# A change to a kernel

A Trainium2 kernel in raw Bass. Each change is traced through the code before it is run; then its result is given, and at the end why.

## The inputs

From the reference program:

~~~python
D_MODEL = 1024
BATCH = 1
SEQ = 512
DEPTH = 2
GRID_W = 64
CTX_LEN = 256
D_MIX = D_MODEL
MLSTM_HEADS = 4
MLSTM_WIDTH = D_MIX // 2
MLSTM_HD = MLSTM_WIDTH // MLSTM_HEADS
MLSTM_CHUNK = 64
SHORT_CONV = 3
N_GATES = 4 * MLSTM_HEADS
FOURIER_HEADS = 4
FOURIER_WIDTH = D_MIX // 4
FOURIER_HD = FOURIER_WIDTH // FOURIER_HEADS
CONV_WIDTH = D_MIX - MLSTM_WIDTH - FOURIER_WIDTH
CONV_K = 31
D_FF = 4 * D_MODEL
Q_OFF = 0
K_OFF = MLSTM_WIDTH
V_OFF = 2 * MLSTM_WIDTH
O_OFF = 3 * MLSTM_WIDTH
G_OFF = 4 * MLSTM_WIDTH
MLSTM_COLS = 4 * MLSTM_WIDTH + N_GATES
F_OFF = MLSTM_COLS
C_OFF = F_OFF + FOURIER_WIDTH
P_IN = C_OFF + 2 * CONV_WIDTH
EPS = 1e-6
POS_BASE = 10000.0
DEPTH_2 = 1
HEAD_DIM = 64
NSA_HEADS = 8
NSA_KV_HEADS = 2
NSA_GROUP = NSA_HEADS // NSA_KV_HEADS
NSA_WIDTH = NSA_HEADS * HEAD_DIM
KV_WIDTH = NSA_KV_HEADS * HEAD_DIM
N_BRANCH = 3
CMP_LEN = 32
CMP_STRIDE = 16
SEL_BLOCK = 64
SEL_TOPK = 16
WINDOW = 512
FORCE_SCORE = 1e4
POOL_WINDOWS = (2, 4, 8, 16)
def setup_inputs(seed=0):
    out = dict(first_inputs(seed))
    for name, value in second_inputs(seed + 1).items():
        if name != "x":
            out[name + "_2"] = value
    return out
def setup_inputs(seed=0):
    import zlib
    import numpy as np
    out = dict(_drawn_inputs(seed))
    spreads = {}
    factors = {'b_conv_ln': 2.997, 'cmp_pos_k_2': 2.774}
    for name, (base, spread) in spreads.items():
        noise = np.random.default_rng([zlib.crc32(name.encode()), seed]).standard_normal(out[name].shape)
        drawn = base * np.exp(spread * noise) if base else spread * noise
        out[name] = __import__('jax').numpy.asarray(drawn.astype(out[name].dtype))
    for name, factor in factors.items():
        out[name] = (out[name] * factor).astype(out[name].dtype)
    return out
~~~

## The kernel

This version passes the check below. Parts that the changes do not touch are left out, as marked.

~~~python
from contextlib import ExitStack
import numpy as np
import concourse.bass as bass
from concourse import mybir
F32 = mybir.dt.float32
F32R = mybir.dt.float32r
I32 = mybir.dt.int32
ALU = mybir.AluOpType
ACT = mybir.ActivationFunctionType
AXX = mybir.AxisListType.X
P = 128
D = 1024
KC = D // P
TX, TC = 512, 256
T = TX + TC
# ... lines 16 to 18 left out
HD = 128
# ... lines 20 to 23 left out
NCMP = (TX - 32) // 16 + 1
SCALE = 64 ** -0.5
UNITS = [("nsa", c, g, tb) for c in range(4) for tb in range(4) for g in range(2)]
UNITS += [("mem", c, g, tb) for c in range(2) for tb in range(4) for g in range(2)]
PAD = CONV_K // 2
BIG = 1e30
TINY = float(np.finfo(np.float32).tiny)
# ... lines 31 to 38 left out
    at, n = {}, 0
# ... lines 40 to 44 left out
        at[name] = n
# ... lines 46 to 57 left out
        part = np.floor(rest * 2.0 ** bits) / 2.0 ** bits
# ... lines 59 to 64 left out
SLOT = 4096
UNIT = KC * P
RAWS, SPLITS = 4, 3
# ... lines 68 to 72 left out
    at, n = {}, 0
    for name, k in CONSTS:
        at[name] = (n, k)
# ... lines 76 to 80 left out
        self.sem, self.made = sem, 0
class Worker:
    def __init__(self, step):
        self.step, self.seen, self.last = step, {}, None
    def up(self, signal=None):
        signal = signal or self.step
        signal.made += 1
        self.last = (signal.sem, signal.made)
        return signal.sem, 1
    def own(self):
        return self.last
    def next(self, signal, n=1):
        self.seen[signal] = self.seen.get(signal, 0) + n
        return signal.sem, self.seen[signal]
def pt_layout():
    at, n = {}, 0
    for d in range(2):
        for s in range(6):
            for group in ((0, 1, 2, 3), (4, 5)):
                for tb in group:
                    if s >= 4 and tb < 4:
                        seen = True
                    elif (s >= 4) != (tb >= 4):
                        seen = False
                    else:
                        seen = tb >= s if d == 0 else tb <= s
# ... lines 107 to 113 left out
def pt_blocks(both):
    out = []
    for s in (4, 5, 0, 1, 2, 3):
        for d in range(2):
            first = 0 if d == 1 or s >= 4 else s
            lo, hi = (0, TX) if s >= 4 else ((s * P, TX) if d == 0 else (0, (s + 1) * P))
            out.append((s, d, lo, hi, 0, pt_at(d, s, first)))
    for j in range(2 if both else 0):
        for d in range(2):
            lo, hi = (j * P, TC) if d == 0 else (0, (j + 1) * P)
            out.append((4 + j, d, lo, hi, TX, pt_at(d, 4 + j, 4 if d == 1 else 4 + j)))
    return out
def build(nc, a):
    with ExitStack() as ctx:
        def sb(name, shape, dt=F32):
            return ctx.enter_context(nc.sbuf_tensor(name, shape, dt))
        def signal(name):
            return Signal(ctx.enter_context(nc.semaphore(name)))
        X = sb("X", [P, KC, T])
# ... lines 133 to 141 left out
        small = sb("small", [P, 96])
        with nc.sbuf_tensor("H", [P, KC * T], F32) as H, nc.sbuf_tensor("R", [P, 21528], F32) as R, \
                nc.sbuf_tensor("ring", [P, SLOTS * SLOT], F32) as ring, nc.sbuf_tensor("tmp", [P, 2 * T], F32) as tmp:
# ... lines 145 to 149 left out
        psum = ctx.enter_context(nc.psum_tensor("psum", [P, 8, 512], F32))
        def part(buf, at, *shape):
            n = int(np.prod(shape))
            v = buf[:, at:at + n]
            if len(shape) == 2:
                return v.rearrange("p (a b) -> p a b", a=shape[0])
            if len(shape) == 3:
                return v.rearrange("p (a b c) -> p a b c", a=shape[0], b=shape[1])
            if len(shape) == 4:
                return v.rearrange("p (a b c d) -> p a b c d", a=shape[0], b=shape[1], c=shape[2])
            return v
        def rounded_part(name, at, *shape):
            first = max(a for n, a in rounded if n == name and a <= at)
            return part(rounded[name, first], at - first, *shape)
        Hc = part(H, 0, KC, T)
        acol2 = part(R, 20760, 72)
        Q = O = part(R, 0, 4, T)
        K = part(R, 3072, 4, T)
        V = part(R, 6144, 6, 4, 129)
        M2 = part(R, 9240, 4, T)
        ROWS = part(R, 12312, 4, T)
        FZ = part(R, 15384, 2, T)
        PT = part(R, 12312, PT_SIZE)
        HS = part(R, 17688, 6, 4, 128)
        UPAD = part(R, 17688, 2, 828)
        CV = part(R, 19344, 2, T)
        FA = part(R, 17688, 6, 2, 2, 128)
# ... lines 177 to 180 left out
        W_HI_R = [rounded_part("ring", at, KC, P) for at in hi_at]
        W_LO_R = [rounded_part("ring", at + UNIT, KC, P) for at in hi_at]
        HID_HI_R = rounded_part("R", 0, KC, T)
        HID_LO, HID_LO_R = part(R, KC * T, KC, T), rounded_part("R", KC * T, KC, T)
        H_HI_R = rounded_part("H", 0, KC, T)
        low_at = [("R", 18456 + k * T) for k in range(4)] + [("tmp", k * T) for k in range(2)]
        low_at += [("ring", SLOT + 2 * SPLITS * UNIT + k * T) for k in range(2)]
        H_LO = [part({"R": R, "tmp": tmp, "ring": ring}[name], at, T) for name, at in low_at]
        H_LO_R = [rounded_part(name, at, T) for name, at in low_at]
        ACC = part(R, 12312, KC, T)
        GR = part(tmp, 0, 2, T)
        Q2, KS, KW = part(R, 0, 4, TX), part(R, 2048, TX), part(R, 2560, TX)
        KRAW, VRAW = part(R, 3072, TX), part(R, 3584, TX)
        VS, VW = part(R, 4096, 4, P), part(R, 4608, 4, P)
        ZN, VP, ZP = part(R, 5120, 4, TX), part(R, 7168, 2, TX), part(R, 8192, 2, TX)
        QM, ZM = part(R, 9216, 2, TX), part(R, 10240, 2, TX)
        MK, MV = part(R, 11264, 2, TC), part(R, 11776, 2, TC)
# ... lines 198 to 209 stand in the diff
            return con[:, at:at + n]
        def col(name, i=0, layer=None, n=1):
            at = COL[name if layer is None else (name, layer)] + i
            return cols[:, at:at + n]
        ident, ones, ones64, rope_turn = (const(n) for n in ("ident", "ones", "ones64", "rope_turn"))
        eps = const("eps")
        pe_step, dve_step, act_step = signal("pe_step"), signal("dve_step"), signal("act_step")
        pe_tile_for = {"dve": signal("pe_tile_for_dve"), "act": signal("pe_tile_for_act")}
        dve_bank_free, act_bank_free = signal("dve_bank_free"), signal("act_bank_free")
        bank_free = {"dve": dve_bank_free, "act": act_bank_free}
        dve_ready_pe, act_ready_pe = signal("dve_ready_for_pe"), signal("act_ready_for_pe")
        dve_ready_act, act_ready_dve = signal("dve_ready_for_act"), signal("act_ready_for_dve")
# ... lines 222 to 227 stand in the diff
        s_x = ctx.enter_context(nc.semaphore("x_loaded"))
        s_pos = ctx.enter_context(nc.semaphore("grid_loaded"))
        s_rows = ctx.enter_context(nc.semaphore("gate_rows_moved"))
        s_mem = ctx.enter_context(nc.semaphore("mem_loaded"))
        s_tok = ctx.enter_context(nc.semaphore("positions_loaded"))
        s_out = ctx.enter_context(nc.semaphore("out_stored"))
# ... lines 234 to 240 stand in the diff
        units = []
# ... lines 242 to 260 stand in the diff
            return sq if d == 1 else rs
        @block.tensor
        def _(pe):
            w = Worker(pe_step)
            norm_reads = [0]
            def panel(src, kc, width):
                n = len(panels)
                panels.append([src, kc, width, None])
                pe.wait_ge(slot_loaded[n % SLOTS], 16 * (n // SLOTS + 1))
# ... lines 270 to 285 stand in the diff
                    pe.wait_ge(act_norm_read.sem, norm_reads[0])
                pe.wait_ge(*w.next(act_ready_pe))
                for i, (c0, n) in enumerate(streams):
                    mm = pe.matmul(psum[:, 6 + i, 0:n], ones, Hc[:, k, c0:c0 + n], start=k == 0, stop=k == chunks - 1)
                    if k == chunks - 1:
                        mm.then_inc(*w.up(pe_norm_sum))
# ... lines 292 to 295 left out
            def project(wt, chunk, streams, src, order, reader, wait_each=None):
                for i, (c0, n) in enumerate(streams):
                    b = tile(reader)
                    for k in order:
                        if wait_each and i == 0:
                            pe.wait_ge(*w.next(wait_each))
                        mm = pe.matmul(b[:, 0:n], wt[:, k, chunk * P:chunk * P + P], src(k)[:, c0:c0 + n],
                                       start=k == order[0], stop=k == order[-1])
                    mm.then_inc(*w.up(pe_tile_for[reader]))
            def project_split(src, streams, upper, lower, reader, wait_each=None):
                n = len(units)
                pe.wait_ge(*w.next(pool_ready_pe))
                hi, lo = W_HI_R[n % SPLITS], W_LO_R[n % SPLITS]
                for i, (c0, n) in enumerate(streams):
                    b = tile(reader)
                    for k in range(KC):
# ... lines 312 to 314 left out
                        pe.matmul(b[:, 0:n], hi[:, k, :], up, start=k == 0, stop=False)
                        pe.matmul(b[:, 0:n], hi[:, k, :], low, start=False, stop=False)
                        mm = pe.matmul(b[:, 0:n], lo[:, k, :], up, start=False, stop=k == KC - 1)
                    mm.then_inc(*w.up(pe_tile_for[reader]))
# ... lines 319 to 326 left out
            def ada(layer, panels_of):
                for n in panels_of:
                    wt = panel(a["w_ada"][layer, :, n * 512:(n + 1) * 512], KC, 512)
# ... lines 330 to 342 left out
            def layer_program(layer):
# ... lines 344 to 346 left out
                nb = 6 if both else 4
# ... lines 348 to 355 left out
                wt = win("conv")
# ... lines 357 to 359 left out
                wt = win("gates")
# ... lines 361 to 373 left out
                for name, some in (("k", all_streams), ("q", streams)):
                    wt = win(name)
# ... lines 376 to 389 left out
                wt = win("v")
# ... lines 391 to 427 left out
                for hd in range(HEADS):
# ... lines 429 to 449 left out
                    for d in range(2):
                        for g in ((0, 1, 2), (3, 4, 5)) if both else ((0, 1, 2), (3,)):
                            b = tile("dve")
                            for i, tb in enumerate(g):
                                keys = [s for s in (4, 5, 0, 1, 2, 3) if pt_at(d, s, tb) is not None]
# ... lines 455 to 469 left out
                for half in range(2):
                    wt = panel(a["w_out"][layer, :, half * 512:(half + 1) * 512], KC, 512)
# ... lines 472 to 511 left out
            for k in range(KC):
                pe.wait_ge(*w.next(act_ready_pe))
                if k == 0:
                    pe.wait_ge(act_norm_read.sem, norm_reads[0])
                mm = pe.matmul(psum[:, 6, 0:TC], ones, Hc[:, k, 0:TC], start=k == 0, stop=k == KC - 1)
            mm.then_inc(*w.up(pe_norm_sum))
            norm_reads[0] += 1
            pe.wait_ge(*w.next(dve_ready_pe, KC))
            wt = panel(a["w_mem_kv_2"][0], KC, 512)
            for m in range(2):
                project(wt, m, [(0, TC)], lambda k: MEM[:, k, :], list(range(KC)), "act")
            by_token(wt, range(2), 256, 256, lambda k: MEM[:, k, :], "act")
# ... lines 524 to 527 left out
            for i, (c0, n) in enumerate(PANELS2):
                wt = panel(a["w_in_2"][0, :, c0:c0 + n], KC, n)
                for m in range({1: 3, 2: 1}.get(i, 4)):
                    project(wt, m, [X_COLS], h, list(range(KC)), "act", dve_ready_pe if i == m == 0 else None)
                if i == 1:
                    by_token(wt, range(4), 384, 128, h, "act")
                if i == 2:
                    by_token(wt, range(4), 128, 152, h, "act")
                panel_done()
            for i, win in enumerate((KWIN, VWIN)):
                pe.wait_ge(*w.next(dve_ready_pe))
                wt = part(panel_raw(a["w_cmp1"][i], SLOT), 0, 32, P)
                b = tile("act")
                for j in range(32):
                    mm = pe.matmul(b[:, 0:NCMP], wt[:, j, :], win[:, :, j], start=j == 0, stop=j == 31)
                mm.then_inc(*w.up(pe_tile_for["act"]))
                panel_done()
            wt = part(panel_raw(a["w_small"], 512), 0, 4, P)
            pe.wait_ge(*w.next(act_ready_pe))
# ... lines 547 to 553 stand in the diff
                pe.matmul(b[:, 0:TX], wt[:, 2 + c, :], VP[:, c, :], start=True, stop=True).then_inc(*w.up(pe_tile_for["dve"]))
            panel_done()
            for i in range(len(heads) + 1):
                if i < len(heads):
                    pe.wait_ge(*w.next(act_ready_pe))
                    n = heads[i][1]
                    b = tile("act")
                    pe.matmul(b[:, 0:n], ones64, tmp[:, (i % 2) * TX:(i % 2) * TX + n], start=True,
                                        stop=True).then_inc(*w.up(pe_tile_for["act"]))
                if i and heads[i - 1][3]:
                    pe.wait_ge(*w.next(dve_ready_pe))
                    z, n = heads[i - 1][0:2]
# ... lines 566 to 613 stand in the diff
                for m in range(4):
                    project(wt, m, [X_COLS], lambda k: Y[:, k, :], list(range(KC)), "dve")
                panel_done()
        @block.vector
        def _(dve):
            w = Worker(dve_step)
            st = iter(tiles["dve"])
            def tile():
                return psum[:, next(st)]
            def recip_rs(c0, n):
                dve.wait_ge(*w.next(act_ready_dve))
                dve.reciprocal(rs[:, c0:c0 + n], rs[:, c0:c0 + n]).then_inc(*w.up())
            def apply_norm(streams, gslot, dst):
# ... lines 627 to 629 left out
                for k in range(KC):
                    for s, (c0, n) in enumerate(streams):
                        ins = dve.scalar_tensor_tensor(out=dst[:, k, c0:c0 + n], in0=X[:, k, c0:c0 + n],
                                                       scalar=gsc[:, gslot, k, s:s + 1], in1=rs[:, c0:c0 + n],
                                                       op0=ALU.mult, op1=ALU.mult)
                        ins.then_inc(*w.up(dve_ready_act if s == len(streams) - 1 else None))
            def apply_norm_split(streams, layer, gslot, section):
# ... lines 637 to 639 left out
                for k in range(KC + 1):
                    if k < KC:
                        for s, (c0, n) in enumerate(streams):
                            ins = dve.scalar_tensor_tensor(out=H_LO[k][:, c0:c0 + n], in0=X[:, k, c0:c0 + n],
                                                           scalar=gsc[:, gslot, k, s:s + 1], in1=rs[:, c0:c0 + n],
                                                           op0=ALU.mult, op1=ALU.mult)
                            ins.then_inc(*w.up(dve_ready_act if s == len(streams) - 1 else None))
                    if k:
                        dve.wait_ge(*w.next(act_ready_dve))
                        for s, (c0, n) in enumerate(streams):
                            ins = dve.scalar_tensor_tensor(out=H_LO_R[k - 1][:, c0:c0 + n],
# ... lines 651 to 655 left out
            def ada(layer, panels_of):
                for n in panels_of:
                    dve.wait_ge(*w.next(pe_tile_for["dve"]))
                    b = tile()
                    for s in range(2):
                        ins = dve.tensor_tensor(mod[:, layer, 4 * n:4 * n + 4, s],
# ... lines 662 to 685 left out
            def layer_program(layer):
# ... lines 687 to 811 left out
                for hd in range(HEADS):
# ... lines 813 to 839 left out
                    for d in range(2):
                        for g in ((0, 1, 2), (3, 4, 5)) if both else ((0, 1, 2), (3,)):
# ... lines 842 to 854 left out
                            for i, tb in enumerate(g):
                                if d == 0:
                                    ins = dve.tensor_scalar(HS[:, tb, hd, :], bv[:, i, 0:128], den[:, i:i + 1], None,
                                                            ALU.mult)
                                else:
                                    ins = dve.scalar_tensor_tensor(out=HS[:, tb, hd, :], in0=bv[:, i, 0:128],
# ... lines 861 to 910 left out
                for q in range(QUARTERS):
                    for k in range(KC):
                        hi, low = HID_HI_R[:, k, 0:tn], HID_LO[:, k, 0:tn]
# ... lines 914 to 932 left out
            dve.memset(small[:, :], 0.0).then_inc(*w.up())
# ... lines 934 to 936 left out
            for k in range(KC):
                dve.tensor_tensor(X[:, k, 0:TX], X[:, k, 0:TX], Hc[:, k, 0:TX], ALU.add).then_inc(*w.up())
            dve.wait_ge(*w.own())
            dve.sem_inc(*w.up(dve_ready_act))
# ... lines 941 to 945 left out
            dve.sem_inc(*w.up(dve_ready_sp))
            recip_rs(0, TC)
            dve.wait_ge(*w.own())
            for k in range(KC):
                dve.scalar_tensor_tensor(out=MEM[:, k, :], in0=MEM[:, k, :], scalar=col("g_mem_2", k),
                                               in1=rs[:, 0:TC], op0=ALU.mult, op1=ALU.mult).then_inc(*w.up(dve_ready_pe))
            dve.wait_ge(*w.own())
            dve.sem_inc(*w.up(dve_ready_act))
            dve.wait_ge(s_tok, 16)
            kk = POOLT[:, 0, :]
            dve.tensor_scalar(SIN, COS.bitcast(I32), const("rope_freq"), None, ALU.mult).then_inc(*w.up())
            dve.wait_ge(*w.own())
            dve.tensor_scalar(kk, SIN, 1.0 / TWO_PI, ROUND, ALU.mult, ALU.add).then_inc(*w.up())
            dve.wait_ge(*w.own())
            dve.tensor_scalar(kk, kk, ROUND, None, ALU.subtract).then_inc(*w.up())
            for c in TWO_PI_PARTS:
                dve.wait_ge(*w.own())
                dve.scalar_tensor_tensor(out=SIN, in0=kk, scalar=-c, in1=SIN, op0=ALU.mult, op1=ALU.add).then_inc(*w.up())
            dve.wait_ge(*w.own())
            dve.tensor_scalar(SIN, SIN, PI_BELOW, -PI_BELOW, ALU.min, ALU.max).then_inc(*w.up(dve_ready_act))
            dve.wait_ge(*w.next(act_ready_dve))
# ... lines 967 to 974 stand in the diff
                dve.scalar_tensor_tensor(out=Hc[:, k, 0:TX], in0=X[:, k, 0:TX], scalar=col("g_norm_2", k),
                                               in1=rs[:, 0:TX], op0=ALU.mult, op1=ALU.mult).then_inc(*w.up(dve_ready_pe))
            dve.wait_ge(*w.next(act_ready_dve))
            for raw, win, pos in ((KRAW, KWIN, "cmp_pos_k_2"), (VRAW, VWIN, "cmp_pos_v_2")):
                for part_ in range(2):
                    src = raw[:, 16 * part_:16 * part_ + 16 * NCMP].rearrange("p (n j) -> p n j", j=16)
                    dve.tensor_tensor(win[:, :, 16 * part_:16 * part_ + 16], src,
                                            col(pos, 16 * part_, n=16).unsqueeze(1).to_broadcast([P, NCMP, 16]),
                                            ALU.add).then_inc(*w.up())
                dve.wait_ge(*w.own())
                dve.sem_inc(*w.up(dve_ready_pe))
            dve.wait_ge(*w.next(act_ready_dve))
            for c in range(2):
                cur, lo = VP[:, c, :], 0
                where = {0: cur}
                for i, sh in enumerate((1, 2) if c == 0 else (1, 2, 4, 8)):
                    if sh == (2, 8)[c]:
                        where[0], lo = cur, 64
                    nxt = POOLT[:, i % 2, :]
                    dve.wait_ge(*w.own())
                    dve.tensor_tensor(nxt[lo:, sh:TX], cur[lo:, sh:TX], cur[lo:, 0:TX - sh], ALU.add).then_inc(*w.up())
                    dve.tensor_copy(nxt[lo:, 0:sh], cur[lo:, 0:sh]).then_inc(*w.up())
                    cur = nxt
                for lo, res in ((0, where[0]), (64, cur)):
                    r = res[lo:lo + 64, :]
                    dve.wait_ge(*w.own())
                    dve.tensor_tensor(r[:, 0:16], r[:, 0:16], const("pool_first")[lo:lo + 64, 16 * c:16 * c + 16],
                                            ALU.mult).then_inc(*w.up())
                    dve.wait_ge(*w.own())
                    vp = VP[lo:lo + 64, c, :]
                    dve.scalar_tensor_tensor(out=vp, in0=r, scalar=const("pool_inv")[lo:lo + 64, c:c + 1],
                                                   in1=vp, op0=ALU.mult, op1=ALU.subtract).then_inc(*w.up())
                dve.wait_ge(*w.own())
                dve.sem_inc(*w.up(dve_ready_pe))
            for c in range(2):
                dve.wait_ge(*w.next(pe_tile_for["dve"]))
                b = tile()
                dve.scalar_tensor_tensor(out=Y[:, 4 + c, :], in0=b[:, 0:TX], scalar=col("pool_scale_2", c),
                                              in1=ZP[:, c, :], op0=ALU.mult, op1=ALU.mult).then_inc(*w.up(dve_bank_free))
            for i in range(len(heads) + 1):
                if i < len(heads):
                    z, n, gain, _ = heads[i]
                    r = (rs, sq)[i % 2][:, 0:n]
                    dve.wait_ge(*w.next(act_ready_dve))
                    dve.reciprocal(r, r).then_inc(*w.up())
                    dve.wait_ge(*w.own())
                    dve.scalar_tensor_tensor(out=z, in0=z, scalar=col(gain), in1=r, op0=ALU.mult, op1=ALU.mult).then_inc(*w.up())
                    dve.wait_ge(*w.own())
                    dve.sem_inc(*w.up(dve_ready_act))
                    if heads[i][3]:
                        dve.wait_ge(*w.own())
                        dve.sem_inc(*w.up(dve_ready_pe))
                if i and heads[i - 1][3]:
                    z, n, _, sl = heads[i - 1]
                    dve.wait_ge(*w.next(pe_tile_for["dve"]))
                    b = tile()
                    t0, t1 = POOLT[:, 0, 0:n], POOLT[:, 1, 0:n]
                    dve.wait_ge(*w.own())
                    dve.tensor_tensor(t0, z, COS[:, sl], ALU.mult).then_inc(*w.up())
                    dve.tensor_tensor(t1, b[:, 0:n], SIN[:, sl], ALU.mult).then_inc(*w.up(dve_bank_free))
                    dve.wait_ge(*w.own())
# ... lines 1036 to 1082 stand in the diff
                z, k = (ZN, c) if kind == "nsa" else (ZM, 6 + c)
                dve.wait_ge(*w.next(pe_tile_for["dve"]))
# ... lines 1085 to 1098 stand in the diff
                dve.wait_ge(*w.next(pe_tile_for["dve"]))
                b = tile()
                dve.tensor_tensor(X[:, k, 0:TX], b[:, 0:TX], X[:, k, 0:TX], ALU.add).then_inc(*w.up(dve_bank_free))
            dve.wait_ge(*w.own())
            dve.sem_inc(*w.up(dve_ready_sp))
        @block.scalar
        def _(act):
            w = Worker(act_step)
            st = iter(tiles["act"])
            def tile():
                return psum[:, next(st)]
            def squares(src, streams, each=False):
                n = sum(q[1] for q in streams)
                for k in range(KC):
                    if each:
                        act.wait_ge(*w.next(dve_ready_act))
# ... lines 1115 to 1119 left out
            def roots(streams, count):
                for i, (c0, n) in enumerate(streams):
                    act.wait_ge(*w.next(pe_norm_sum))
                    act.activation(rs[:, c0:c0 + n], psum[:, 6 + i, 0:n], ACT.Sqrt, scale=1.0 / count,
                                   bias=eps).then_inc(*w.up(act_norm_read))
                    act.wait_ge(*w.own())
                    act.sem_inc(*w.up(act_ready_dve))
            def ada(panels_of):
                for n in panels_of:
                    act.wait_ge(*w.next(pe_tile_for["act"]))
                    b = tile()
                    act.copy(adarow[:, n % 2, :], b[:, :]).then_inc(*w.up(act_bank_free))
# ... lines 1132 to 1139 left out
            def uppers(streams, layer, section):
                for k in range(KC):
                    act.wait_ge(*w.next(dve_ready_act))
                    for s, (c0, n) in enumerate(streams):
                        m = mod[:, layer, section * 8 + k, s:s + 1]
                        ins = act.activation(H_HI_R[:, k, c0:c0 + n], H_LO[k][:, c0:c0 + n], ACT.Identity,
                                             bias=m)
# ... lines 1147 to 1152 left out
            def layer_program(layer):
# ... lines 1154 to 1184 left out
                act.activation(ROWS[0:4, 1:4:2, :], ROWS[0:4, 1:4:2, :], ACT.Exp,
                               scale=-1.0).then_inc(*w.up(act_ready_dve))
# ... lines 1187 to 1197 left out
                for k in range(2):
                    act.wait_ge(*w.next(dve_ready_act))
                    act.activation(M2[:, 2 + k, 0:tn], M2[:, 2 + k, 0:tn], ACT.Silu,
                                   scale=col("g_conv_ln", k, layer), bias=col("b_conv_ln", k, layer)).then_inc(*w.up())
# ... lines 1202 to 1214 left out
                for hd in range(HEADS):
# ... lines 1216 to 1224 left out
                    for s, d, lo, hi, t0, at in pt_blocks(both):
                        wv = PT[:, at:at + hi - lo]
                        if t0 == 0 and s >= 4:
                            act.activation(wv, g_rows(d)[:, lo:hi], ACT.Exp, scale=-1.0,
                                           bias=av[:, s, d, hd:hd + 1]).then_inc(*w.up(act_ready_dve))
# ... lines 1230 to 1238 left out
                nb = 6 if both else 4
# ... lines 1240 to 1249 left out
                first = mlp_after[layer][1]
# ... lines 1251 to 1301 left out
            def into(dst, func=ACT.Copy, n=TX):
                act.wait_ge(*w.next(pe_tile_for["act"]))
                b = tile()
                act.activation(dst, b[:, 0:n], func).then_inc(*w.up(act_bank_free))
            for c in range(4):
                into(Q2[:, c, :])
            for dst in (KRAW, VRAW, KS):
                into(dst)
            act.wait_ge(*w.own())
            act.sem_inc(*w.up(act_ready_dve))
            for i in range(4):
                into(VS[:, i, :], n=P)
            into(KW)
            for i in range(4):
                act.wait_ge(*w.next(pe_tile_for["act"]))
                b = tile()
                act.copy(VW[:, i, :], b[:, 0:P]).then_inc(*w.up())
                act.activation(GATE[:, i, :], b[:, P:P + 24], ACT.Sigmoid).then_inc(*w.up(act_bank_free))
# ... lines 1320 to 1324 left out
            act.sem_inc(*w.up(act_ready_dve))
# ... lines 1326 to 1329 left out
            for c in range(2):
                into(ZM[:, c, :], ACT.Silu)
            for dst in (HIDK, HIDV):
                into(dst, ACT.Gelu_apprx_tanh, NCMP)
            act.wait_ge(*w.own())
            act.sem_inc(*w.up(act_ready_pe))
# ... lines 1336 to 1342 stand in the diff
                act.activation(tmp[:, (i % 2) * TX:(i % 2) * TX + n], z, ACT.Square).then_inc(*w.up(act_ready_pe))
            head_square(0)
            for i in range(len(heads)):
                if i + 1 < len(heads):
                    head_square(i + 1)
                if i >= 2:
                    act.wait_ge(*w.next(dve_ready_act))
                n = heads[i][1]
                act.wait_ge(*w.next(pe_tile_for["act"]))
                b = tile()
                act.activation((rs, sq)[i % 2][:, 0:n], b[:, 0:n], ACT.Sqrt, bias=eps).then_inc(*w.up(act_bank_free))
# ... lines 1354 to 1384 stand in the diff
            for n in range(len(units)):
                pool.wait_ge(*w.next(act_ready_pool))
                pool.tensor_tensor(W_LO_R[n % SPLITS], RAW[n % RAWS], W_HI_R[n % SPLITS].bitcast(F32),
                                   ALU.subtract).then_inc(*w.up(pool_ready_pe))
        @block.sync
        def _(sp):
# ... lines 1391 to 1397 left out
            def load(n):
                src, kc, width, _ = panels[n]
# ... lines 1400 to 1407 left out
            def load_unit(n):
                if n >= RAWS:
                    sp.wait_ge(pool_ready_pe.sem, n - RAWS + 1)
                sp.dma_start(RAW[n % RAWS], units[n][0].rearrange("(k p) n -> p k n", p=P)).then_inc(raw_loaded[n % RAWS], 16)
            n = 0
            for layer in range(LAYERS):
# ... lines 1414 to 1420 left out
                stop, first = mlp_after[layer]
# ... lines 1422 to 1437 left out
def constants():
# ... lines 1439 to 1441 left out
        at, n = CONST[name]
# ... lines 1443 to 1447 left out
    turn = np.zeros((P, P))
# ... lines 1449 to 1462 left out
    hide = np.zeros((P, 4 * NCMP))
    for tb in range(4):
# ... lines 1465 to 1483 left out
def grid():
    rows = TX // 64
# ... lines 1486 to 1561 left out
~~~

## The check

Each version is built for the chip and then run in the instruction-level simulator with its race detector on. The run must end, and the outputs must be finite and agree with the reference within bounds. A version can fail by a data race, a semaphore race, a deadlock, NaN or inf, wrong values, a read of memory that it has not written, or a refusal by the build. The simulator fills memory that was never written with NaN and refuses most reads of bytes that still belong to an earlier tile.

## Change 1, to the kernel above

~~~diff
--- before.py
+++ after.py
@@ -198,12 +198,14 @@
         MEM = part(R, 12288, KC, TC)
         KWIN, VWIN = part(R, 14336, NCMP, 32), part(R, 15360, NCMP, 32)
         COS, SIN = part(R, 16384, TX), part(R, 16896, TX)
-        PROB = part(R, 17408, 2, 1152)
+        PROB = part(R, 17408, 2, 2, TX)
         GATE = part(R, 19712, 4, 24)
-        KCMP, VCMP = part(R, 19808, NCMP), part(R, 19840, P)
+        KCMP = part(R, 19808, NCMP)
         HIDK, HIDV = part(R, 19968, NCMP), part(R, 20000, NCMP)
         POOLT = part(R, 20032, 2, TX)
-        PROBT = part(R, 12288, 2, 9, P)
+        PROBT = part(R, 12288, 2, 8, P)
+        VCMP, DIAG = part(R, 14336, 4, P), part(R, 15360, 2, 2, P)
+        CMP, CMPT = part(H, 4096, 2, 4, 4, 32), part(H, 5120, 8, P)
         Y = part(H, 0, KC, TX)
         def const(name):
             at, n = CONST[name]
@@ -222,6 +224,7 @@
         dve_ready_sp = signal("dve_ready_for_sp")
         act_ready_pool, pool_ready_pe = signal("act_ready_for_pool"), signal("pool_ready_for_pe")
         raw_loaded = [ctx.enter_context(nc.semaphore(f"raw{i}_loaded")) for i in range(RAWS)]
+        act_scores_read = signal("act_scores_read")
         pe_norm_sum, act_norm_read = signal("pe_norm_sum"), signal("act_norm_read")
         slot_loaded = [ctx.enter_context(nc.semaphore(f"slot{i}_loaded")) for i in range(SLOTS)]
         s_first = ctx.enter_context(nc.semaphore("vectors_loaded"))
@@ -234,7 +237,6 @@
         panels = []
         marks = {}
         tiles = {"dve": [], "act": []}
-        shared = []
         frees = {"dve": 0, "act": 0}
         bank_turn = [(b, None, 0) for b in range(6)]
         rows_after = {}
@@ -242,19 +244,14 @@
         mlp_after = {}
         memory_after = []
         block = ctx.enter_context(nc.Block())
-        def prob_blocks(u):
+        def keys_seen(u):
             kind, _, _, tb = UNITS[u]
-            if kind == "mem":
-                return [P, 2 * P]
-            n = tb + 1
-            return [0] + [P * (1 + i) for i in range(2 * n)]
+            return (TC, 1) if kind == "mem" else ((tb + 1) * P, 2)
         heads = [(MK[:, c, :], TC, "g_k_mem_2", None) for c in range(2)]
         heads += [(Q2[:, c, :], TX, "g_q_nsa_2", slice(0, TX)) for c in range(4)]
         heads += [(KS, TX, "g_k_slc_2", slice(0, TX)), (KW, TX, "g_k_win_2", slice(0, TX))]
         heads += [(QM[:, c, :], TX, "g_q_mem_2", None) for c in range(2)]
         heads += [(KCMP, NCMP, "g_k_cmp_2", slice(31, TX, 16))]
-        def prob_at(u, j, n):
-            return P if UNITS[u][0] == "mem" else (0, P, P + n)[j]
         def Hs_gate(s, n):
             return rs[:, 0:n] if s == 0 else rs[:, TX:TX + n]
         def g_rows(d):
@@ -270,16 +267,13 @@
                 return part(ring, n % SLOTS * SLOT, kc, width)
             def panel_done():
                 panels[-1][3] = w.last
-            def tile(reader, last=None):
-                last = last or reader
-                n, who, count = bank_turn.pop(0)
+            def tile(reader, turn=bank_turn):
+                n, who, count = turn.pop(0)
                 if who:
                     pe.wait_ge(bank_free[who].sem, count)
                 tiles[reader].append(n)
-                if last != reader:
-                    shared.append(n)
-                frees[last] += 1
-                bank_turn.append((n, last, frees[last]))
+                frees[reader] += 1
+                turn.append((n, reader, frees[reader]))
                 return psum[:, n]
             def norm_step(k, streams, chunks):
                 if k == 0 and norm_reads[0]:
@@ -547,7 +541,9 @@
             b = tile("act")
             pe.matmul(b[:, 0:NCMP], wt[:, 0, :], HIDK, start=True, stop=True).then_inc(*w.up(pe_tile_for["act"]))
             b = tile("act")
-            pe.matmul(b[0:NCMP, 0:P], HIDV, wt[:, 1, :], start=True, stop=True).then_inc(*w.up(pe_tile_for["act"]))
+            for i in range(4):
+                mm = pe.matmul(b[32 * i:32 * i + NCMP, 0:P], HIDV, wt[:, 1, :], start=True, stop=True)
+            mm.then_inc(*w.up(pe_tile_for["act"]))
             for c in range(2):
                 pe.wait_ge(*w.next(dve_ready_pe))
                 b = tile("dve")
@@ -566,48 +562,71 @@
                     b = tile("dve")
                     pe.matmul(b[:, 0:n], rope_turn, z, start=True, stop=True).then_inc(*w.up(pe_tile_for["dve"]))
             pe.wait_ge(act_norm_read.sem, norm_reads[0])
-            bank_turn[:0] = [(6, None, 0), (7, None, 0)]
+            for _, who, count in bank_turn:
+                if who:
+                    pe.wait_ge(bank_free[who].sem, count)
+            turned_banks, result_banks = [(4, None, 0), (5, None, 0)], [(6, None, 0), (7, None, 0)]
             def scores(u):
                 kind, c, g, tb = UNITS[u]
                 lo, hi = 64 * g, 64 * g + 64
+                n, _ = keys_seen(u)
                 if kind == "mem":
                     q, keys = QM[lo:hi, c, tb * P:tb * P + P], [MK[lo:hi, c, :]]
                 else:
-                    n = (tb + 1) * P
-                    q, keys = Q2[lo:hi, c, tb * P:tb * P + P], [KCMP[lo:hi, :], KS[lo:hi, 0:n], KW[lo:hi, 0:n]]
-                for k in keys:
-                    b = tile("dve", "act")
-                    pe.matmul(b[:, 0:k.shape[1]], q, k, start=True, stop=True).then_inc(*w.up(pe_tile_for["dve"]))
+                    q, keys = Q2[lo:hi, c, tb * P:tb * P + P], [KS[lo:hi, 0:n], KW[lo:hi, 0:n]]
+                if u >= 2:
+                    pe.wait_ge(*w.next(act_scores_read))
+                first = 2 * (u % 2)
+                tiles["dve"].append(first)
+                for j, k in enumerate(keys):
+                    mm = pe.matmul(psum[:, first + j, 0:n], q, k, start=True, stop=True)
+                mm.then_inc(*w.up(pe_tile_for["dve"]))
             def turn(u):
                 pe.wait_ge(*w.next(dve_ready_pe))
-                blocks = prob_blocks(u)
-                for i in range(0, len(blocks), 4):
-                    b = tile("act")
-                    for j, at in enumerate(blocks[i:i + 4]):
-                        mm = pe.transpose(b[:, j * P:j * P + P], PROB[:, u % 2, at:at + P], ident)
+                n, branches = keys_seen(u)
+                for j in range(branches):
+                    b = tile("act", turn=turned_banks)
+                    for i in range(n // P):
+                        mm = pe.matmul(b[:, i * P:i * P + P], PROB[:, u % 2, j, i * P:i * P + P], DIAG[:, u % 2, j, :],
+                                       start=True, stop=True)
                     mm.then_inc(*w.up(pe_tile_for["act"]))
             def values(u):
                 pe.wait_ge(*w.next(act_ready_pe))
                 kind, c, g, tb = UNITS[u]
                 lo, hi = 64 * g, 64 * g + 64
                 if kind == "mem":
-                    v = [MV[:, i, (2 * c + g) * 64:(2 * c + g) * 64 + 64] for i in range(2)]
+                    v = [(MV[:, i, (2 * c + g) * 64:(2 * c + g) * 64 + 64], PROBT[:, u % 2, i, :]) for i in range(2)]
                 else:
-                    v = [VCMP[:, lo:hi]] + [VS[:, i, lo:hi] for i in range(tb + 1)]
-                    v += [VW[:, i, lo:hi] for i in range(tb + 1)]
-                b = tile("dve")
-                for i, vi in enumerate(v):
-                    mm = pe.matmul(b[lo:hi, 0:P], vi, PROBT[:, u % 2, i, :], start=i == 0, stop=i == len(v) - 1)
+                    v = [(VCMP[:, tb, lo:hi], CMPT[:, 4 * g + c, :])]
+                    v += [(VS[:, i, lo:hi], PROBT[:, u % 2, i, :]) for i in range(tb + 1)]
+                    v += [(VW[:, i, lo:hi], PROBT[:, u % 2, 4 + i, :]) for i in range(tb + 1)]
+                b = tile("dve", turn=result_banks)
+                for i, (vi, probs) in enumerate(v):
+                    mm = pe.matmul(b[lo:hi, 0:P], vi, probs, start=i == 0, stop=i == len(v) - 1)
                 mm.then_inc(*w.up(pe_tile_for["dve"]))
             pe.wait_ge(*w.next(dve_ready_pe))
-            scores(0)
-            for u in range(len(UNITS)):
-                if u + 1 < len(UNITS):
-                    scores(u + 1)
-                if u:
-                    values(u - 1)
-                turn(u)
-            values(len(UNITS) - 1)
+            for g in range(2):
+                b = tile("dve", turn=result_banks)
+                for c in range(4):
+                    for tb in range(4):
+                        o = 32 * (4 * c + tb)
+                        mm = pe.matmul(b[:, o:o + NCMP], Q2[64 * g:64 * g + 64, c, tb * P:tb * P + P],
+                                       KCMP[64 * g:64 * g + 64, :], start=True, stop=True)
+                mm.then_inc(*w.up(pe_tile_for["dve"]))
+            pe.wait_ge(*w.next(dve_ready_pe))
+            for g in range(2):
+                b = tile("act", turn=turned_banks)
+                for c in range(4):
+                    mm = pe.transpose(b[:, c * P:c * P + P], CMP[:, g, c, :, :].rearrange("p t n -> p (t n)"), ident)
+                mm.then_inc(*w.up(pe_tile_for["act"]))
+            for u in range(len(UNITS) + 3):
+                if u < len(UNITS):
+                    scores(u)
+                if 0 <= u - 2 < len(UNITS):
+                    turn(u - 2)
+                if 0 <= u - 3:
+                    values(u - 3)
+            bank_turn[:] = [(b, None, 0) for b in range(8)]
             pe.wait_ge(*w.next(dve_ready_pe))
             for half in range(2):
                 wt = panel(a["w_out_2"][0, :, half * 512:(half + 1) * 512], KC, 512)
@@ -967,8 +986,6 @@
             dve.tensor_tensor(COS, COS, COS, ALU.mult).then_inc(*w.up())
             dve.wait_ge(*w.own())
             dve.tensor_scalar(COS, COS, -2.0, 1.0, ALU.mult, ALU.add).then_inc(*w.up())
-            dve.memset(VCMP, 0.0).then_inc(*w.up())
-            dve.memset(PROB[:, :, 0:P], 0.0).then_inc(*w.up())
             recip_rs(*X_COLS)
             dve.wait_ge(*w.own())
             for k in range(KC):
@@ -1036,47 +1053,70 @@
                     dve.tensor_tensor(z, t0, t1, ALU.add).then_inc(*w.up())
             dve.wait_ge(*w.own())
             dve.sem_inc(*w.up(dve_ready_pe))
-            def parts_of(u):
+            top = small[:, 32:64].rearrange("p (g c t) -> p g c t", g=2, c=4)
+            total = small[:, 64:96].rearrange("p (g c t) -> p g c t", g=2, c=4)
+            gates = GATE.rearrange("p t (g c j) -> p g c t j", g=2, c=4)
+            hidden = const("cmp_hide")[:, 0:4 * NCMP].rearrange("p (t n) -> p t n", t=4)
+            dve.memset(CMP.rearrange("p g c t n -> p (g c t n)"), 0.0).then_inc(*w.up())
+            dve.wait_ge(*w.own())
+            for g in range(2):
+                dve.wait_ge(*w.next(pe_tile_for["dve"]))
+                b = tile().rearrange("p (c t n) -> p c t n", c=4, t=4)
+                for c in range(4):
+                    ins = dve.tensor_tensor(CMP[:, g, c, :, 0:NCMP], b[:, c, :, 0:NCMP], hidden, ALU.add)
+                    if c < 3:
+                        ins.then_inc(*w.up())
+                ins.then_inc(*w.up(dve_bank_free))
+            seen = CMP.rearrange("p g c t n -> p (g c t) n")[:, :, 0:NCMP]
+            dve.wait_ge(*w.own())
+            dve.tensor_reduce(small[:, 32:64], seen, AXX, ALU.max).then_inc(*w.up())
+            dve.wait_ge(*w.own())
+            dve.tensor_scalar(small[:, 32:64], small[:, 32:64], -BIG / 10, None, ALU.max).then_inc(*w.up())
+            dve.wait_ge(*w.own())
+            dve.tensor_tensor(seen, seen, small[:, 32:64].unsqueeze(2).to_broadcast([P, 32, NCMP]),
+                              ALU.subtract).then_inc(*w.up(dve_ready_act))
+            dve.wait_ge(*w.next(act_ready_dve))
+            dve.tensor_reduce(small[:, 64:96], seen, AXX, ALU.add).then_inc(*w.up())
+            dve.wait_ge(*w.own())
+            dve.tensor_scalar(small[:, 64:96], small[:, 64:96], TINY, None, ALU.max).then_inc(*w.up())
+            dve.wait_ge(*w.own())
+            dve.reciprocal(small[:, 64:96], small[:, 64:96]).then_inc(*w.up())
+            dve.wait_ge(*w.own())
+            for g in range(2):
+                dve.tensor_tensor(total[:, g], total[:, g], gates[:, g, :, :, 0], ALU.mult).then_inc(*w.up())
+            dve.wait_ge(*w.own())
+            dve.tensor_tensor(seen, seen, small[:, 64:96].unsqueeze(2).to_broadcast([P, 32, NCMP]),
+                              ALU.mult).then_inc(*w.up(dve_ready_pe))
+            def highest(u):
+                n, branches = keys_seen(u)
+                o = 16 * (u % 2)
+                dve.wait_ge(*w.next(pe_tile_for["dve"]))
+                first = next(st)
+                if branches == 2:
+                    for j in range(2):
+                        b = psum[:, first + j, n - P:n]
+                        dve.tensor_tensor(b, b, const("hide_s_gt_t"), ALU.add).then_inc(*w.up())
+                    dve.wait_ge(*w.own())
+                dve.tensor_reduce(small[:, o:o + branches], psum[:, first:first + branches, 0:n], AXX,
+                                  ALU.max).then_inc(*w.up())
+                dve.wait_ge(*w.own())
+                dve.tensor_scalar(small[:, o + 4:o + 4 + branches], small[:, o:o + branches], -SCALE, None,
+                                  ALU.mult).then_inc(*w.up(dve_ready_act))
+            def over_sums(u):
                 kind, c, g, tb = UNITS[u]
-                if kind == "mem":
-                    return [(TC, 0, None)]
-                n = (tb + 1) * P
-                return [(NCMP, 0, const("cmp_hide")[:, tb * NCMP:(tb + 1) * NCMP]), (n, tb * P, const("hide_s_gt_t")),
-                        (n, tb * P, const("hide_s_gt_t"))]
-            def highest(u):
-                o = 16 * (u % 2)
-                ps = parts_of(u)
-                for j, (n, h0, hide) in enumerate(ps):
-                    dve.wait_ge(*w.next(pe_tile_for["dve"]))
-                    b = tile()
-                    if hide is not None:
-                        m = hide.shape[1]
-                        dve.tensor_tensor(b[:, h0:h0 + m], b[:, h0:h0 + m], hide, ALU.add).then_inc(*w.up())
-                        dve.wait_ge(*w.own())
-                    dve.tensor_reduce(small[:, o + j:o + j + 1], b[:, 0:n], AXX, ALU.max).then_inc(*w.up())
-                dve.wait_ge(*w.own())
-                dve.tensor_scalar(small[:, o + 4:o + 4 + len(ps)], small[:, o:o + len(ps)], -BIG / 10, -SCALE,
-                                        ALU.max, ALU.mult).then_inc(*w.up(dve_ready_act))
-            def normalise(u):
-                kind, c, g, tb = UNITS[u]
+                n, branches = keys_seen(u)
                 o = 16 * (u % 2) + 8
-                ps = parts_of(u)
                 dve.wait_ge(*w.next(act_ready_dve))
-                den = small[:, o:o + len(ps)]
-                dve.tensor_scalar(den, den, TINY, None, ALU.max).then_inc(*w.up())
-                dve.wait_ge(*w.own())
+                den = small[:, o:o + branches]
                 dve.reciprocal(den, den).then_inc(*w.up())
                 dve.wait_ge(*w.own())
                 if kind == "nsa":
                     hd = 4 * g + c
-                    dve.tensor_tensor(den, den, GATE[:, tb, 3 * hd:3 * hd + 3], ALU.mult).then_inc(*w.up())
+                    dve.tensor_tensor(den, den, GATE[:, tb, 3 * hd + 1:3 * hd + 3], ALU.mult).then_inc(*w.up())
                     dve.wait_ge(*w.own())
-                for j, (n, _, _) in enumerate(ps):
-                    at = prob_at(u, j, n)
-                    pr = PROB[:, u % 2, at:at + n]
-                    dve.tensor_scalar(pr, pr, den[:, j:j + 1], None, ALU.mult).then_inc(*w.up())
-                dve.wait_ge(*w.own())
-                dve.sem_inc(*w.up(dve_ready_pe))
+                for j in range(branches):
+                    dve.tensor_scalar(DIAG[:, u % 2, j, :], ident, den[:, j:j + 1], None,
+                                      ALU.mult).then_inc(*w.up(dve_ready_pe if j == branches - 1 else None))
             def gated(u):
                 kind, c, g, tb = UNITS[u]
                 lo, hi = 64 * g, 64 * g + 64
@@ -1085,14 +1125,13 @@
                 b = tile()
                 dve.tensor_tensor(Y[lo:hi, k, tb * P:tb * P + P], b[lo:hi, 0:P], z[lo:hi, c, tb * P:tb * P + P],
                                        ALU.mult).then_inc(*w.up(dve_bank_free))
-            highest(0)
-            for u in range(len(UNITS)):
-                normalise(u)
-                if u + 1 < len(UNITS):
-                    highest(u + 1)
-                if u:
-                    gated(u - 1)
-            gated(len(UNITS) - 1)
+            for u in range(len(UNITS) + 3):
+                if u < len(UNITS):
+                    highest(u)
+                if 0 <= u - 1 < len(UNITS):
+                    over_sums(u - 1)
+                if 0 <= u - 3:
+                    gated(u - 3)
             dve.wait_ge(*w.own())
             dve.sem_inc(*w.up(dve_ready_pe))
             for k in range(KC):
@@ -1336,7 +1375,15 @@
             into(KCMP, n=NCMP)
             act.wait_ge(*w.next(pe_tile_for["act"]))
             b = tile()
-            act.copy(VCMP[0:NCMP, :], b[0:NCMP, 0:P]).then_inc(*w.up(act_bank_free))
+            act.activation(VCMP, ident.unsqueeze(1).to_broadcast([P, 4, P]), ACT.Copy,
+                           scale=0.0).then_inc(*w.up())
+            act.wait_ge(*w.own())
+            for i in range(4):
+                rows = slice(32 * i, 32 * i + NCMP)
+                ins = act.copy(VCMP[rows, i, :], b[rows, 0:P])
+                if i < 3:
+                    ins.then_inc(*w.up())
+            ins.then_inc(*w.up(act_bank_free))
             act.wait_ge(*w.own())
             def head_square(i):
                 z, n = heads[i][0:2]
@@ -1354,31 +1401,38 @@
                 act.wait_ge(*w.own())
                 act.sem_inc(*w.up(act_ready_dve))
             act.wait_ge(*w.next(dve_ready_act, 2))
-            banks = iter(shared)
+            act.wait_ge(*w.next(dve_ready_act))
+            seen = CMP.rearrange("p g c t n -> p (g c t) n")[:, :, 0:NCMP]
+            act.activation(seen, seen, ACT.Exp, scale=SCALE).then_inc(*w.up(act_ready_dve))
+            for g in range(2):
+                act.wait_ge(*w.next(pe_tile_for["act"]))
+                b = tile()
+                act.copy(CMPT[:, 4 * g:4 * g + 4, :], b[:, :].rearrange("p (c t) -> p c t", c=4)).then_inc(*w.up(act_bank_free))
             def exps(u):
+                n, branches = keys_seen(u)
                 o = 16 * (u % 2)
-                kind, c, g, tb = UNITS[u]
                 act.wait_ge(*w.next(dve_ready_act))
-                for j, n in enumerate([TC] if kind == "mem" else [NCMP, (tb + 1) * P, (tb + 1) * P]):
-                    at = prob_at(u, j, n)
-                    act.activation(PROB[:, u % 2, at:at + n], psum[:, next(banks), 0:n], ACT.Exp, scale=SCALE,
-                                        bias=small[:, o + 4 + j:o + 5 + j], accum_out=small[:, o + 8 + j:o + 9 + j]).then_inc(*w.up(act_bank_free))
+                first = 2 * (u % 2)
+                for j in range(branches):
+                    act.activation(PROB[:, u % 2, j, 0:n], psum[:, first + j, 0:n], ACT.Exp, scale=SCALE,
+                                   bias=small[:, o + 4 + j:o + 5 + j],
+                                   accum_out=small[:, o + 8 + j:o + 9 + j]).then_inc(*w.up(act_scores_read if j == branches - 1 else None))
                 act.wait_ge(*w.own())
                 act.sem_inc(*w.up(act_ready_dve))
             def turned(u):
-                nb = len(prob_blocks(u))
-                for i in range(0, nb, 4):
-                    m = min(4, nb - i)
+                n, branches = keys_seen(u)
+                for j in range(branches):
                     act.wait_ge(*w.next(pe_tile_for["act"]))
                     b = tile()
-                    act.copy(PROBT[:, u % 2, i:i + m, :], b[:, 0:m * P].rearrange("p (i t) -> p i t", t=P)).then_inc(*w.up(act_bank_free))
+                    act.copy(PROBT[:, u % 2, 4 * j:4 * j + n // P, :],
+                             b[:, 0:n].rearrange("p (i t) -> p i t", t=P)).then_inc(*w.up(act_bank_free))
                 act.wait_ge(*w.own())
                 act.sem_inc(*w.up(act_ready_pe))
-            exps(0)
-            for u in range(len(UNITS)):
-                if u + 1 < len(UNITS):
-                    exps(u + 1)
-                turned(u)
+            for u in range(len(UNITS) + 2):
+                if 0 <= u - 2:
+                    turned(u - 2)
+                if u < len(UNITS):
+                    exps(u)
         @block.gpsimd
         def _(pool):
             w = Worker(None)
~~~

### Trace

1. Hunks in order.
 - Layout: `PROB` becomes 2x2x512, `PROBT` 2x8x128, `VCMP` 4x128 at R 14336, `DIAG` at R 15360, `CMP`/`CMPT` in H at 4096/5120.
 - A new semaphore `act_scores_read`; `shared` goes.
 - `keys_seen` replaces `prob_blocks` and `prob_at`.
 - `tile` takes a bank list `turn`.
 - `VCMP` is produced by four matmuls at partitions 0/32/64/96.
 - PE attention: scores in banks 0-3, turned in 4-5, results in 6-7, compressed branch up front, transposes replaced by matmuls with `DIAG`.
 - DVE: two memsets go; batched compressed softmax, `highest`, `over_sums`, new loop.
 - ACT: `VCMP` zeroing and copies, `CMP` exp, `CMPT` copies, new loop.

2. Layout. NCMP = 31. `PROB` spans 17408..19456, below GATE at 19712. `PROBT` spans 12288..14336, exactly MEM's old range. `VCMP` spans 14336..14848, inside KWIN (14336..15328). `DIAG` spans 15360..15872, inside VWIN, below COS at 16384. Y is 0..4096 in H, `CMP` 4096..5120, `CMPT` 5120..6144, and H has 8*768 = 6144 columns. `part` handles four dimensions. All fit.

3. Do old readers still use those bytes? KWIN and VWIN are read by the `w_cmp1` matmuls, which precede the HIDV matmul on PE. ACT zeroes `VCMP` after waiting for that matmul's `pe_tile_for["act"]`; matmuls complete in program order, so KWIN is finished. DVE writes `DIAG` and `CMP` after later `pe_tile_for["dve"]` waits, which also lie behind the Hc projections. Closed by those waits.

4. `VCMP` content. `ACT.Copy, scale=0.0` on finite `ident` writes zeros to all 4x128 columns; then an own wait; then rows 32i..32i+30 of block i are copied from the same PSUM rows. Are the four matmuls legal? M = 31, output starts 0, 32, 64, 96, one quadrant each; the Trainium skill's tensor-engine page allows column tiles at those starts, and its PSUM page clears written bits only per bank and quadrant, so the four starts do not disturb each other. One PE increment after the last, one `act_bank_free` after the fourth copy: one tile, one free. ACT's copies start at quadrant boundaries with 31 rows. Row 32i+31 is never read from PSUM.

5. Bank handover. `for _, who, count in bank_turn` waits until every earlier user of banks 0-5 has freed. Banks 6 and 7 are covered by `act_norm_read`. `bank_turn[:] =` alters the same list that the default argument bound, so the output projection takes banks 0..7.

6. Compressed scores. PE waits for DVE's post-heads `dve_ready_pe`. g=0 takes bank 6, g=1 bank 7; sixteen single matmuls write columns 32*(4c+tb)..+31. The row groups sit in separate banks. DVE memsets all of `CMP`, then adds `b[:, c, :, 0:NCMP]` (PSUM) and `hidden` (SBUF): one PSUM input, and the unwritten column 31 is not read. One `dve_bank_free` per g matches `frees["dve"]`.

7. Compressed softmax. Reduce gives [P,32] into small 32..63; clamp at -1e29 leaves fully hidden rows near -1e30+1e29, so Exp gives 0. The sum is clamped to TINY, the reciprocal is about 8.5e37, finite, and multiplies 0. Is the gate order right? Old code used 3*(4g+c)+j; `(g c j)` with g=2, c=4 indexes the same, transposed to c, t like `total`. ACT's additional `dve_ready_act` wait is met by the subtract, `act_ready_dve` by the Exp, and PE's second `dve_ready_pe` by the final multiply. Each dependent DVE step has an own wait.

8. `CMPT`. Transposing `CMP[:, g, c]` puts (t, n) on partitions and queries on columns. `VCMP[:, tb, lo:hi]` is non-zero only on rows 32tb..32tb+30, so the product selects tile tb. Column 31 is zero from the memset. All operands are initialised.

9. Tile order. PE trip u appends scores(u), then values(u-3); DVE does `highest(u)` and `gated(u-3)`: identical. There are 48 units, so trips 0..50. u=0: only scores, bank 0. u=3: scores bank 2, turn(1), values(0). u=50: only values(47). ACT consumes two transpose tiles, then turned tiles in branch order, two for nsa and one for mem, as PE makes them. `tiles["dve"]` gets one entry per scores call and `highest` does one `next(st)`, with one `pe_tile_for["dve"]`; scores banks touch no free counter on either side.

10. Could scores(u) overwrite live scores? For u=2 PE waits `act_scores_read` at 1, raised by the last branch of exps(0); exps(0) itself waited for highest(0). Banks 0-1 are then free. u=47 waits for 46, exps(45). In-order ACT makes the first branch finished too.

11. Is there a cycle? At trip u, scores(u) needs exps(u-2); turn(u-2) needs over_sums(u-2), on DVE in trip u-1, needing exps(u-2) again. ACT's turned(u-2) precedes exps(u), and PE issues turn(u-2) without needing exps(u). values(u-3) needs turned(u-3), on ACT in trip u-1. Bank 4 for turn(u-2) needs turned(u-3). Every need points to an older trip; no cycle forms.

12. Buffer reuse at u and u-2. `PROB`: exps(u) follows turned(u-2), which waited for all PE tiles of turn(u-2). `DIAG`: over_sums(u) waits exps(u), hence turn(u-2) is done. `PROBT`: turned(u) waits turn(u), issued after values(u-2). small o+4: highest(u) follows over_sums(u-2), which waited exps(u-2). small o+8: exps(u) waits highest(u), behind the `DIAG` reads of unit u-2 on DVE. Each chain is semaphore-backed.

13. Arithmetic. `PROB` block as stationary times `DIAG` gives prob[q,key]*den[q] transposed. The removed zero memset mattered only for padding; now just 0:n is read, all written by Exp. Without the TINY clamp the denominator is at least about 1, since the row's maximum from `highest` is subtracted in the Exp, so the maximum's own term is 1. The mask goes on columns n-P..n, the old tb*P. The two-bank reduce is one access; the Trainium skill's advanced page allows reading several PSUM banks. Mem reads slots 0..1; nsa reads 0..tb and 4..4+tb, as `turned` writes.

14. Exit. The final `dve_ready_pe` follows all gated reads; ACT's last reads of banks 0-5 precede through over_sums and `act_ready_pe`. Banks 0..7 without a wait are safe.

15. Weighing. No fault was found. The riskiest new access is the write of `DIAG[u % 2]` against PE's read for u-2, closed by `dve.wait_ge(*w.next(act_ready_dve))` behind `turned(u - 2)`. Residual doubt lies in the build's acceptance of the partition-96 matmul and the scaled broadcast Copy. The forecast is a pass.

Verdict before the run: it passes the check (chance of passing: 84 in 100).

### Result

The version passed the check.

## Why change 1 passed

A near version failed with a data race:

~~~text
PsumBankConflict: PSUM bank conflict (core 0): PE WRITE(psum) and the earlier Activation READ(psum) both use PSUM bank 2, partitions 0-31, and nothing orders them: the earlier instruction is Activation instruction #812 and engine PE is only synchronized with Activation instructions through #811.
Prior Instruction I-14336 : ACT Activation wait:S[dve_ready_for_act]>=217 out=[dt.float32@R_set+18432:[[21528, 128], [1, 256]], dt.float32@small_set+24:[[96, 128], [1, 1]]] in=[dt.float32@psum_set+1024:[[4096, 128], [1, 256]], dt.float32@small_set+20:[[96, 128], [1, 1]], 0.125, 0] func=ActivationFunctionType.Exp  update:S[act_bank_free]++1
[cut]
~~~

From that version to this one (the hunks that bear on the fault; one other is left out):

~~~diff
--- before.py
+++ after.py
@@ -225,4 +225,5 @@
         act_ready_pool, pool_ready_pe = signal("act_ready_for_pool"), signal("pool_ready_for_pe")
         raw_loaded = [ctx.enter_context(nc.semaphore(f"raw{i}_loaded")) for i in range(RAWS)]
+        act_scores_read = signal("act_scores_read")
         pe_norm_sum, act_norm_read = signal("pe_norm_sum"), signal("act_norm_read")
         slot_loaded = [ctx.enter_context(nc.semaphore(f"slot{i}_loaded")) for i in range(SLOTS)]
@@ -267,12 +268,11 @@
             def panel_done():
                 panels[-1][3] = w.last
-            def tile(reader, last=None, turn=bank_turn):
-                last = last or reader
+            def tile(reader, turn=bank_turn):
                 n, who, count = turn.pop(0)
                 if who:
                     pe.wait_ge(bank_free[who].sem, count)
                 tiles[reader].append(n)
-                frees[last] += 1
-                turn.append((n, last, frees[last]))
+                frees[reader] += 1
+                turn.append((n, reader, frees[reader]))
                 return psum[:, n]
             def norm_step(k, streams, chunks):
@@ -566,6 +566,5 @@
                 if who:
                     pe.wait_ge(bank_free[who].sem, count)
-            pairs, turned_banks = [(0, None, 0), (2, None, 0)], [(4, None, 0), (5, None, 0)]
-            result_banks = [(6, None, 0), (7, None, 0)]
+            turned_banks, result_banks = [(4, None, 0), (5, None, 0)], [(6, None, 0), (7, None, 0)]
             def scores(u):
                 kind, c, g, tb = UNITS[u]
@@ -576,6 +575,8 @@
                 else:
                     q, keys = Q2[lo:hi, c, tb * P:tb * P + P], [KS[lo:hi, 0:n], KW[lo:hi, 0:n]]
-                tile("dve", "act", pairs)
-                first = tiles["dve"][-1]
+                if u >= 2:
+                    pe.wait_ge(*w.next(act_scores_read))
+                first = 2 * (u % 2)
+                tiles["dve"].append(first)
                 for j, k in enumerate(keys):
                     mm = pe.matmul(psum[:, first + j, 0:n], q, k, start=True, stop=True)
@@ -1412,9 +1413,9 @@
                 o = 16 * (u % 2)
                 act.wait_ge(*w.next(dve_ready_act))
-                first = (0, 2)[u % 2]
+                first = 2 * (u % 2)
                 for j in range(branches):
                     act.activation(PROB[:, u % 2, j, 0:n], psum[:, first + j, 0:n], ACT.Exp, scale=SCALE,
                                    bias=small[:, o + 4 + j:o + 5 + j],
-                                   accum_out=small[:, o + 8 + j:o + 9 + j]).then_inc(*w.up(act_bank_free if j == branches - 1 else None))
+                                   accum_out=small[:, o + 8 + j:o + 9 + j]).then_inc(*w.up(act_scores_read if j == branches - 1 else None))
                 act.wait_ge(*w.own())
                 act.sem_inc(*w.up(act_ready_dve))
~~~

The change could most easily have broken at reuse of score banks 0-3. The rule comes from the code: a shared counter can stand for one tile only if the reader increments it in the order in which PE numbered the tiles.

In the near version `scores(u)` took its number from `frees["act"]` before `turn(u - 2)` did, while ACT incremented `act_bank_free` in `turned(u - 2)` before `exps(u)`. For a mem unit with a mem unit two before it, number N for the scores was thus met by the single turned copy; the Exp made N+1. `scores(u + 2)`, waiting for N, could overwrite the bank. For nsa units, `turn(u - 1)` likely covered this by accident: its second bank waits for N+2. Unit 33, a mem unit with an nsa unit two before it, is open as well: `turned(31)` copies two tiles, so its Exp made N+2, while `turn(32)` takes a single bank and waits only for N+1.

The message fits. Offset 1024 is bank 2, R 18432 is `PROB[:, 1, 0]`, width is 256, and branch 0 already updates `act_bank_free`, so it is an odd mem unit. PE was synchronised through #811, one short of #812.

Here only the last Exp of each unit raises `act_scores_read`, and `if u >= 2: pe.wait_ge(*w.next(act_scores_read))` asks for u-1, the total after `exps(u - 2)`. `act_bank_free` in the attention loop now counts only turned copies, in one order on both engines.

On a chip. No chip run of this version is shown, and a pass in the simulator leaves that open.

The trace in hindsight. Step 10 decided it: it tied the wait to `act_scores_read`, and its count holds (u=47 waits for 46, raised by units 0..45). Step 11 has two false statements. "Every need points to an older trip" is not so: on ACT `turned(u-2)` needs `turn(u-2)` of the same trip, and `exps(u)` needs `scores(u)` and `highest(u)` of that trip; these follow the issue order, so no cycle arises. "Bank 4 for turn(u-2) needs turned(u-3)" holds for nsa units; between mem units, one tile each alternates banks, so `turned(u-4)` is needed. The pass settles, for this build, the doubts of step 15: the partition-96 matmul and the broadcast Copy are accepted.

To carry over. When several kinds of tile on one reader share a free-counter, compare the order in which the producer numbers them with the order in which the reader frees them; where a pipelined loop swaps the two, look for a counter of its own.
